# A change to a kernel

A Trainium2 kernel in Tile. Each change is traced through the code before it is run; then its result is given, and at the end why.

## The inputs

From the reference program:

~~~python
D_MODEL = 1024
BATCH = 1
SEQ = 512
DEPTH = 1
CHUNK = 64
N_MEM = 256
N_MIXERS = 3
MIXER_W = D_MODEL
GDN_DK = 128
GDN_DV = 128
GDN_HEADS = MIXER_W // GDN_DV
GDN_KW = GDN_HEADS * GDN_DK
GDN_VW = GDN_HEADS * GDN_DV
GDN_QKV = 2 * GDN_KW + GDN_VW
CONV_K = 4
ML_DQK = 64
ML_DV = 128
ML_HEADS = MIXER_W // ML_DV
ML_KW = ML_HEADS * ML_DQK
ML_VW = ML_HEADS * ML_DV
SB_DH = 64
SB_HEADS = MIXER_W // SB_DH
SB_W = SB_HEADS * SB_DH
SB_BLOCK = 128
MEM_HEADS = 4
MEM_DH = 128
MEM_W = MEM_HEADS * MEM_DH
MIX_W = MIXER_W + MEM_W
GDN_IN = GDN_QKV + GDN_VW + 2 * GDN_HEADS + MEM_W
ML_IN = 2 * ML_KW + 2 * ML_VW + 2 * ML_HEADS + MEM_W
SB_IN = 3 * SB_W + MEM_W
D_FF = -(-8 * D_MODEL // (3 * 256)) * 256
N_GDN = (DEPTH + 2) // N_MIXERS
N_ML = (DEPTH + 1) // N_MIXERS
N_SB = DEPTH // N_MIXERS
EPS = 1e-6
DEPTH_2 = 2
N_HEADS = 16
N_KV_GROUPS = 2
HEADS_PER_GROUP = N_HEADS // N_KV_GROUPS
HEAD_DIM = 64
N_KV_PARTS = 6
N_BRANCH = 3
L_CMP = 32
STRIDE_CMP = 16
L_SLC = 64
def setup_inputs(seed=0):
    out = dict(first_inputs(seed))
    for name, value in second_inputs(seed + 1).items():
        if name != "x":
            out[name + "_2"] = value
    return out
def setup_inputs(seed=0):
    import zlib
    import numpy as np
    out = dict(_drawn_inputs(seed))
    spreads = {}
    factors = {'mem_norm': 8.0,
     'norm_post_mix': 3.124,
     'norm_pre_ffn': 2.921,
     'norm_post_ffn': 4.241,
     'gdn_out_norm': 3.266,
     'a_norm_2': 2.773,
     'a_pw1_b_2': 6.736,
     'a_dw_b_2': 3.74,
     'a_ln_b_2': 7.18,
     'a_pw2_b_2': 4.327,
     'kv_norm_2': 4.971,
     'cmp_pos_k_2': 8.0,
     'cmp_pos_v_2': 3.985,
     'b_norm_2': 8.0}
    for name, (base, spread) in spreads.items():
        noise = np.random.default_rng([zlib.crc32(name.encode()), seed]).standard_normal(out[name].shape)
        drawn = base * np.exp(spread * noise) if base else spread * noise
        out[name] = __import__('jax').numpy.asarray(drawn.astype(out[name].dtype))
    for name, factor in factors.items():
        out[name] = (out[name] * factor).astype(out[name].dtype)
    return out
~~~

## The kernel

This version passes the check below. Parts that the changes do not touch are left out, as marked.

~~~python
from contextlib import ExitStack
import numpy as np
import concourse.bass as bass
import concourse.tile as tile
from concourse import mybir
from concourse._compat import with_exitstack
F32 = mybir.dt.float32
F32R = mybir.dt.float32r
BF16 = mybir.dt.bfloat16
AF = mybir.ActivationFunctionType
ALU = mybir.AluOpType
AX = mybir.AxisListType
PSUM = bass.MemoryType.PSUM
P = 128
S = 512
D = 1024
KD = D // P
FF = 2816
KF = FF // P
NH = 8
NB = S // P
EPS = 1e-6
NEG = -1e30
NQH = 16
CMP = 31
NG = 8
C_PE, C_GP = 3, 1
C_ID, C_TRI, C_DM, C_LV = 0, 128, 256, 512
C_M16, C_I16, C_M32, C_H16, C_EO = 768, 896, 912, 1040, 1072
C_REV, C_I32 = 1074, 1106
C_POS, C_CAUS, C_CPOS, C_CM, C_VA, C_SL = 1138, 1650, 1778, 1810, 1938, 1942
C_ALL = 1958
_VECS = [("norm_pre_mix", 8), ("gdn_conv", 96), ("gdn_out_norm", 1), ("mem_norm", 8), ("norm_post_mix", 8),
# ... lines 34 to 36 left out
VAT = {n: sum(c for _, c in _VECS[:i]) for i, (n, _) in enumerate(_VECS)}
VROWS = sum(c for _, c in _VECS)
def constants():
# ... lines 40 to 49 left out
    hi = (sl.view(np.uint32) & np.uint32(0xFFFFF000)).view(np.float32)
    lo = sl - hi
# ... lines 52 to 57 left out
    for qb in range(NB):
        ok = (16 * np.arange(32)[None, :] + 31 <= qb * P + row) & (np.arange(32)[None, :] < CMP)
        c[:, C_CM + 32 * qb:C_CM + 32 * (qb + 1)] = np.where(ok, 0.0, NEG)
        c[:, C_VA + qb] = qb * P + i >= 31
    c[:, C_CAUS:C_CAUS + P] = np.where(col > row, NEG, 0.0)
    c[:, C_M16:C_M16 + P] = row // 16 == col // 16
    c[:, C_M32:C_M32 + P] = row // 32 == col // 32
# ... lines 65 to 70 left out
HALF = (slice(0, S // 2), slice(S // 2, S))
class Mix:
    def __init__(self, slow=1.0):
        self.clock, self.streams, self.slow = 0.0, [], slow
    def add(self, gen, rank):
        self.streams.append([rank, len(self.streams), gen, self.clock, None])
    def step(self):
        live = sorted(self.streams, key=lambda t: t[:2])
        ok = [t for t in live if t[4] is None or t[4]()]
        if not ok:
            raise RuntimeError("all streams wait")
        now = [t for t in ok if t[3] <= self.clock + 1e-9]
        if not now:
            self.clock = min(t[3] for t in ok)
            return
        t = now[0]
# ... lines 87 to 90 left out
            return
        if callable(got):
            t[4] = got
            return
        t[4] = None
        self.clock += got[0]
        t[3] = self.clock + got[1] * self.slow
    def run(self):
        while self.streams:
            self.step()
@with_exitstack
def body(ctx, tc, I, out, dump=None):
    nc = tc.nc
    dump = dump or (lambda *a: None)
    const = ctx.enter_context(tc.tile_pool(name="const", bufs=1))
    act = ctx.enter_context(tc.tile_pool(name="act", bufs=72))
    wraw = ctx.enter_context(tc.tile_pool(name="wraw", bufs=3))
    whi = ctx.enter_context(tc.tile_pool(name="whi", bufs=4))
    wlo = ctx.enter_context(tc.tile_pool(name="wlo", bufs=4))
    sm = ctx.enter_context(tc.tile_pool(name="sm", bufs=3))
    psm = ctx.enter_context(tc.tile_pool(name="psm", bufs=3, space=PSUM))
    psg = ctx.enter_context(tc.tile_pool(name="psg", bufs=4, space=PSUM))
    pso = ctx.enter_context(tc.tile_pool(name="pso", bufs=1, space=PSUM))
    def slot(name, dt=F32):
        return act.tile([P, S], dt, tag="s", name=name)
    def bank(name):
        return psg.tile([P, S], F32, tag="g", name=name)
    def small(name, w, tag="sm"):
        if tag in ("cpr", "w2", "cht", "ch", "ckt", "cp2"):
            return slot(name)[:, 0:w]
        return sm.tile([P, w], F32, tag=f"{tag}{w}", name=name)
    V, A, T, G = nc.vector, nc.scalar, nc.tensor, nc.gpsimd
    table = [None]
    def lnexp():
        if table[0] != "lnexp":
            tc.keep_in_program_order(A.preload_act_table_set("natural_log_exp_and_others"))
            table[0] = "lnexp"
    def af(o, i, func, **k):
        if func in (AF.Ln, AF.Exp):
            lnexp()
        elif func not in (AF.Copy, AF.Square):
            table[0] = func
        return A.activation(o, i, func, **k)
    lnexp()
    cst = const.tile([P, 256], F32, name="cst")
    nc.scalar.dma_start(out=cst, in_=I["cst"][:, 0:256])
    ident, triu = cst[:, 0:P], cst[:, P:2 * P]
    ones = const.tile([P, P], F32, name="ones")
    V.memset(ones, 1.0)
    onesr = const.tile([P, P], F32R, name="onesr")
    V.tensor_copy(onesr, ones)
    epst = const.tile([P, 1], F32, name="epst")
    V.memset(epst, EPS)
    vecs = const.tile([P, 256], F32, name="vecs")
    for i in range(2):
        rows = slot(f"vrows{i}")
        n = min(P, VROWS - i * P)
        nc.scalar.dma_start(out=rows[0:n, 0:P], in_=I["vec"][i * P:i * P + n, :])
        ps = bank(f"vps{i}")
        T.transpose(ps[:, 0:n], rows[0:n, 0:P], ident[0:n, 0:n])
        A.copy(vecs[:, i * P:i * P + n], ps[:, 0:n])
    def colvec(name, j=0, n=KD):
        at = VAT[name] + j * n
        return vecs[:, at:at + n]
    def split(name, src, scale=None):
        hi, lo = slot(name + "h", F32R), slot(name + "l", F32R)
        if scale is None:
            A.copy(hi, src)
            V.tensor_tensor(lo, src, hi.bitcast(F32), ALU.subtract)
        else:
            af(hi, src, AF.Copy, scale=scale)
            V.scalar_tensor_tensor(lo, src, scale, hi.bitcast(F32), ALU.mult, ALU.subtract)
        return hi, lo
    def weights(name, W, k0, nk, c0, w, pad=None):
        raw = wraw.tile([P, 1024], F32, tag="raw", name=f"{name}_r")
        hi = whi.tile([P, 1024], F32R, tag="hi", name=f"{name}_h")
        lo = wlo.tile([P, 1024], F32R, tag="lo", name=f"{name}_l")
        n = nk * (pad or w)
        raw, hi, lo = (t[:, 0:n].rearrange("p (k c) -> p k c", k=nk) for t in (raw, hi, lo))
        if pad:
            V.memset(raw[:, :, w:pad], 0.0)
        at = 0
        for a, n in [(c0, w)] if isinstance(c0, int) else c0:
            d = nc.sync.dma_start(out=raw[:, :, at:at + n],
                                  in_=W[k0 * P:(k0 + nk) * P, a:a + n].rearrange("(k p) c -> p k c", p=P))
            if len(loaded) < 4:
                tc.keep_in_program_order(d)
            at += n
        A.copy(hi, raw)
        idle = len(loaded) < 3 or name[0:2] in ("wk", "wq", "wv", "wz") or name in on_pool
        (G if idle else V).tensor_tensor(lo, raw, hi.bitcast(F32), ALU.subtract)
        return hi, lo
    def prod(ps, wh, wl, x, first, last):
        xh, xl = x
        T.matmul(ps, wh, xh, start=first, stop=False)
        T.matmul(ps, wh, xl, start=False, stop=False)
        T.matmul(ps, wl, xh, start=False, stop=last)
    def ksplit(kt, cnt):
        n = -(-kt * cnt // 8)
        a = [kt // n + (i < kt % n) for i in range(n)]
        return [(sum(a[:i]), a[i]) for i in range(n)]
    def pairs(c0, n):
        return [(c0 + 256 * i, 2) for i in range(n // 2)] + ([(c0 + 128 * (n - 1), 1)] if n % 2 else [])
    plan, loaded, place = [], {}, {}
    AHEAD = 1
    def planned(name, W, kt, groups, pad=None, w=None):
        place[name] = len(plan)
        for c0, cnt in groups:
            for k0, nk in ksplit(kt, cnt):
                at = c0 if isinstance(c0, int) else [(a, n * P) for a, n in c0]
                plan.append((f"{name}_{c0 if isinstance(c0, int) else 'a'}_{k0}", W, k0, nk, at, w or cnt * P, pad))
    def unit(i, ahead=AHEAD):
        for j in range(i, min(i + 1 + ahead, len(plan))):
            if j not in loaded:
                loaded[j] = weights(*plan[j])
        return loaded[i]
    def dense_g(name, xs, groups, evac, n=S, skip=0):
        kt = len(xs)
        m = sum(c for _, c in groups[:skip])
        u = place[name] + sum(len(ksplit(kt, c)) for _, c in groups[:skip])
        for c0, cnt in groups[skip:]:
            pss = [bank(f"{name}{m + j}") if cnt > 2 else psm.tile([P, S], F32, tag="m", name=f"{name}{m + j}")
                   for j in range(cnt)]
            for k0, nk in ksplit(kt, cnt):
                wh, wl = unit(u)
                u += 1
                for j in range(cnt):
                    for k in range(nk):
                        cs = slice(j * P, (j + 1) * P)
                        prod(pss[j][:, 0:n], wh[:, k, cs], wl[:, k, cs], xs[k0 + k],
                             k0 + k == 0, k0 + k == kt - 1)
                        if k0 + k == kt - 1:
                            evac(m + j, pss[j][:, 0:n])
                        yield 0.65 * n / S, 0.0
            m += cnt
    def dense_half(name, xs, groups, i, pss, half, ahead):
        kt, cnt, hv = len(xs), groups[i][1], HALF[half]
        u = place[name] + sum(len(ksplit(kt, c)) for _, c in groups[:i])
        for k0, nk in ksplit(kt, cnt):
            wh, wl = unit(u, ahead)
            u += 1
            for k in range(nk):
                for j in range(cnt):
                    cs = slice(j * P, (j + 1) * P)
                    prod(pss[j][:, hv], wh[:, k, cs], wl[:, k, cs], [t[:, hv] for t in xs[k0 + k]],
                         k0 + k == 0, k0 + k == kt - 1)
                yield
    def steps(gen, n=None):
        while n is None or n > 0:
            if next(gen, gen) is gen:
                return
            n = n and n - 1
    def seam(close, cover, squares, stats, operand, first):
        steps(close(0))
        squares(0)
        cb = close(1)
        steps(cb, cover)
        stats(0)
        for m in range(4):
            operand(m, 0)
        steps(cb)
        squares(1)
        for m in range(4, KD):
            operand(m, 0)
        fa = first(0)
        steps(fa, 2)
        stats(1)
        steps(fa)
        for m in range(KD):
            operand(m, 1)
        steps(first(1))
    def narrow_g(name, xs, pad, evac):
        ps = psm.tile([P, S], F32, tag="m", name=name)
        wh, wl = unit(place[name])
        for k in range(KD):
            prod(ps[0:pad, :], wh[:, k, 0:pad], wl[:, k, 0:pad], xs[k], k == 0, k == KD - 1)
        evac(ps[0:pad, :])
        yield 5.2, 0.0
    def dense(*a, **k):
        for _ in dense_g(*a, **k):
            pass
    late = {}
    class Sq:
        def __init__(self, name):
            self.name, self.acc, self.r = name, None, None
        def add(self, src, pool=False):
            sq = slot(self.name + "q")
            late[self.name[0:2]] = af(sq, src, AF.Square).ins
            if self.acc is None:
                self.acc = sq
            else:
                (G if pool else V).tensor_tensor(self.acc, self.acc, sq, ALU.add)
        def rstd(self, n=D):
            if self.r is not None:
                return self.r
            ps = pso.tile([P, S], F32, tag="o", name=self.name + "p")
            T.matmul(ps, ones, self.acc, start=True, stop=True)
            r = slot(self.name + "r")
            af(r, ps, AF.Ln, bias=epst, scale=1.0 / n)
            af(r, r, AF.Exp, scale=-0.5)
            self.r = r
            return r
    def ffn_groups():
        return [([(0, 2), (FF, 2)], 4)] + sum([[(256 * j, 2), (FF + 256 * j, 2)] for j in range(1, KF // 2)], [])
    def add_groups(kt):
        return pairs(0, KD) if kt < 16 else pairs(0, 6) + [(6 * P, 1), (7 * P, 1)]
    W, Wb = I["gdn_w_in"], I["b_w_in_2"]
    planned("ab", W, KD, [(4096, 1)], pad=32, w=16)
    for h in range(NH):
        for nm, ct in (("k", 8 + h), ("q", h), ("v", 16 + h), ("z", 24 + h)):
            planned(f"w{nm}{h}", W, KD, [(ct * P, 1)])
    planned("wqm", W, KD, pairs(4112, 4))
    planned("wmk", I["w_mem_kv"], KD, pairs(0, 4))
    place["wmv"] = len(plan)
    for k0 in range(0, KD, 2):
        plan.append((f"wmv{k0}", I["w_mem_kv"], k0, 2, S, S, None))
    planned("wo", I["w_out"], 12, add_groups(12))
    planned("f1", I["w_ffn_in"], KD, ffn_groups())
    planned("f2", I["w_ffn_out"], KF, add_groups(KF))
    pw1_groups = ([([(D, 1), (0, 1), (D + P, 1), (P, 1)], 4)] +
                  sum([[(D + c * P, 1), (c * P, 1)] for c in range(2, KD)], []))
    planned("p1", I["a_pw1_w_2"], KD, pw1_groups)
    pw2_groups = [(0, 4)] + pairs(4 * P, 4)
    planned("p2", I["a_pw2_w_2"], KD, pw2_groups)
    planned("f3", I["ffn_w_in_2"][0], KD, ffn_groups())
    planned("f4", I["ffn_w_out_2"][0], KF, pairs(0, KD))
    planned("kv", I["w_kv_2"], KD, pairs(0, 6))
    planned("gate", Wb, KD, [(D, 1)], pad=64, w=48)
    for m in range(KD):
        planned(f"q{m}", Wb, KD, [(m * P, 1)])
    planned("bo", I["b_w_out_2"], KD, pairs(0, KD))
    planned("f5", I["ffn_w_in_2"][1], KD, ffn_groups())
    planned("f6", I["ffn_w_out_2"][1], KF, add_groups(KF))
    on_pool = {plan[place[n] + i][0] for n in ('f1', 'p1') for i in range(4)}
    g_pre = colvec("norm_pre_mix")
    def rows_normed(name, src, nb, eng):
        res, sums = [], []
        pin = tc.keep_in_program_order if name == "x" else lambda i: i
        for b in range(nb):
            ss = small(f"{name}ss{b}", 2, f"xss{b}")
            tt = []
            for hf in range(2):
                t = slot(f"{name}{b}_{hf}")
                d = eng.dma_start(out=t, in_=src[b * P:(b + 1) * P, hf * S:(hf + 1) * S])
                pin(d)
                s2 = slot(f"{name}q{b}_{hf}")
                if hf:
                    pin(V.scalar_tensor_tensor(s2, t, 1.0, t, ALU.mult, ALU.mult, accum_out=ss[:, 1:2]))
                else:
                    pin(af(s2, t, AF.Square, accum_out=ss[:, 0:1]))
                tt.append(t)
            res.append(tt)
            sums.append(ss)
            if b:
                finish(name, res, sums, pin, b - 1)
        finish(name, res, sums, pin, nb - 1)
        return res
    def finish(name, res, sums, pin, b):
        rm = small(f"{name}r{b}", 1, "xr")
        pin(V.tensor_tensor(rm, sums[b][:, 0:1], sums[b][:, 1:2], ALU.add))
        pin(af(rm, rm, AF.Ln, bias=epst, scale=1.0 / D))
        pin(af(rm, rm, AF.Exp, scale=-0.5))
        for t in res[b]:
            pin(V.tensor_scalar(t, t, rm, None, ALU.mult))
    xn = rows_normed("x", I["x"], NB, nc.sync)
    xs = []
    for c in range(KD):
        ps = bank(f"xt{c}")
        for b in range(NB):
            T.transpose(ps[:, b * P:(b + 1) * P], xn[b][c // 4][:, (c % 4) * P:(c % 4 + 1) * P], ident)
        xs.append(split(f"u0_{c}", ps, g_pre[:, c:c + 1]))
    ab = slot("ab")
    for _ in narrow_g("ab", xs, 32, lambda ps: V.tensor_copy(ab[0:32, :], ps)):
        pass
    ps = bank("abp")
    for c in range(NB):
        T.transpose(ps[:, 16 * c:16 * (c + 1)], ab[0:16, c * P:(c + 1) * P], ident[0:16, 0:16])
    abn = const.tile([P, NB, 2, NH], F32, name="abn")
    A.copy(abn.rearrange("p a b c -> p (a b c)"), ps[:, 0:64])
    dtb = const.tile([P, 2, NH], F32, name="dtb")
# ... lines 371 to 373 left out
    mag = const.tile([P, 64], F32, name="mag")
# ... lines 375 to 377 left out
    l1p = const.tile([P, NB, 2, NH], F32, name="l1p")
    af(l1p.rearrange("p a b c -> p (a b c)"), mag, AF.Ln, bias=1.0)
    gd = const.tile([P, NB, NH], F32, name="gd")
    V.scalar_tensor_tensor(gd, abn[:, :, 0, :], 0.0, l1p[:, :, 0, :], ALU.max, ALU.add)
    lb = const.tile([P, NB, NH], F32, name="lb")
    V.scalar_tensor_tensor(lb, abn[:, :, 1, :], 0.0, l1p[:, :, 1, :], ALU.min, ALU.subtract)
    beta = const.tile([P, NB, NH], F32, name="beta")
# ... lines 385 to 387 left out
    ps = bank("Gp")
    T.matmul(ps[:, 0:32], triu, gd.rearrange("p a b -> p (a b)"), start=True, stop=True)
    T.matmul(ps[:, 32:64], ones, gd.rearrange("p a b -> p (a b)"), start=True, stop=True)
    Gc = const.tile([P, 2, NB, NH], F32, name="Gc")
    A.copy(Gc.rearrange("p x a b -> p (x a b)"), ps[:, 0:64])
    gl = const.tile([P, NB, NH], F32, name="gl")
# ... lines 394 to 403 left out
    def v4(t):
        return t.rearrange("p (c i) -> p c i", i=P)
    def bl(t, c):
        return t[:, c * P:(c + 1) * P]
    def cbc(col):
        return col.unsqueeze(2).to_broadcast([P, NB, P])
# ... lines 410 to 412 left out
    def gdn_proj(h):
        kqv = heads[h]
        def evac(nm, ct):
            def f(_, ps):
                t = slot(f"{nm}{h}")
                if nm != "z":
                    af(t, ps, AF.Copy, scale=cvw[3][:, ct:ct + 1])
                    for d in (1, 2, 3):
                        V.scalar_tensor_tensor(t[:, d:], ps[:, 0:S - d], cvw[3 - d][:, ct:ct + 1], t[:, d:],
                                               ALU.mult, ALU.add)
                af(t, ps if nm == "z" else t, AF.Silu)
                kqv[nm] = t
            return f
        for i, (nm, ct) in enumerate((("k", 8 + h), ("q", h), ("v", 16 + h), ("z", 24 + h))):
# ... lines 427 to 429 left out
    def gdn_head(h):
# ... lines 431 to 436 left out
        for i, nm in enumerate("kqv"):
# ... lines 438 to 452 left out
        af(lr, ss, AF.Ln, bias=epst)
        V.tensor_scalar(lr, lr, -0.5, None, ALU.mult)
        cs = sm.tile([P, 5, NB], F32, tag="cs", name=f"cs{h}")
# ... lines 456 to 467 left out
        for i, (nm, col, mv) in enumerate((("L", aL, kT), ("P", aP, qT))):
# ... lines 469 to 485 left out
        U, PT = mats
# ... lines 487 to 489 left out
        uc = sm.tile([P, NB, 16], F32, tag="uc", name=f"uc{h}")
        V.tensor_reduce(uc, um.rearrange("p (c b i) -> p c i b", b=8, i=16), AX.X, ALU.add)
        xc = sm.tile([P, NB, 16], F32, tag="xc", name=f"xc{h}")
        V.tensor_copy(xc, i16.unsqueeze(1).to_broadcast([P, NB, 16]))
        for i in range(15, 0, -1):
            w = 16 - i
            br = sm.tile([P, NB, 16], F32, tag="br", name=f"br{h}_{i}")
# ... lines 497 to 516 left out
        def times(name, left, right):
            ps = bank(f"{name}{h}")
            for c in range(NB):
                T.matmul(c3(ps[:, 0:P])[:, c], bl(left, c), c3(right)[:, c], start=True, stop=True)
            return ps[:, 0:P]
# ... lines 522 to 526 left out
        XT = slot(f"XU{h}")
# ... lines 528 to 530 left out
        X = slot(f"X{h}")
# ... lines 532 to 540 left out
        py = bank(f"py{h}_2")
# ... lines 542 to 555 left out
        po = pso.tile([P, S], F32, tag="o", name=f"po{h}")
# ... lines 557 to 592 left out
        af(rs, pr, AF.Ln, bias=epst, scale=1.0 / P)
        af(rs, rs, AF.Exp, scale=-0.5)
# ... lines 595 to 601 left out
    def ev_qm(m, ps):
        t = slot(f"qm{m}")
        A.copy(t, ps)
        qm.append(t)
    g_mem = colvec("mem_norm")
    ms, mk, mv = [], [], []
    def ev_mk(m, ps):
        if m % 2 == 0:
            mk.append(slot(f"mk{m}"))
        w = slice(256 * (m % 2), 256 * (m % 2 + 1))
        A.copy(mk[-1][:, w], ps)
    def mem_proj():
# ... lines 614 to 616 left out
        for c2 in range(KD // 2):
# ... lines 618 to 633 left out
        pv2 = [psm.tile([P, S], F32, tag="m", name=f"mv{b}") for b in range(2)]
        for k0 in range(0, KD, 2):
# ... lines 636 to 648 left out
    def mem_head(h):
# ... lines 650 to 681 left out
        po = pso.tile([P, S], F32, tag="o", name=f"mo{h}")
# ... lines 683 to 686 left out
    hT, xr = [], []
# ... lines 688 to 703 left out
    def projections():
        for h in range(NH):
            yield from gdn_proj(h)
        yield from mem_proj()
# ... lines 708 to 714 left out
    mix.run()
    def opener(name, xin, groups, ev):
        cnt = groups[0][1]
        pss = [bank(f"{name}{j}") for j in range(cnt)]
        def first(half):
            yield from dense_half(name, xin, groups, 0, pss, half, half)
            if half:
                for j in range(cnt):
                    ev(j, pss[j])
        return first
    def normed_add(name, xin, g, h_old, g_next, nxt, next_groups, next_evac, hooks={}):
        yv, sy, sn = [], Sq(name + "y"), Sq(name + "n")
        groups = add_groups(len(xin))
        last = groups[-1][1]
        base = KD - last
        def ev(m, ps):
            t = slot(f"{name}v{m}")
            V.tensor_copy(t, ps)
            yv.append(t)
            sy.add(ps)
            if m in hooks:
                hooks[m]()
            if m == base - 1:
                lnexp()
        dense(name, xin, groups[:-1], ev)
        pss = [psm.tile([P, S], F32, tag="m", name=f"{name}{base + j}") for j in range(last)]
        stat = pso.tile([P, S], F32, tag="o", name=name + "st")
        r, sqs = slot(name + "r"), [slot(f"{name}s{j}") for j in range(last)]
        yv += [slot(f"{name}v{base + j}") for j in range(last)]
        nx = [(slot(f"{name}x{m}h", F32R), slot(f"{name}x{m}l", F32R)) for m in range(KD)]
        def squares(half):
            for j in range(last):
                af(sqs[j][:, HALF[half]], pss[j][:, HALF[half]], AF.Square)
        def stats(half):
            hv = HALF[half]
            T.matmul(stat[:, hv], ones, sy.acc[:, hv], start=True, stop=False)
            for j in range(last):
                T.matmul(stat[:, hv], ones, sqs[j][:, hv], start=False, stop=j == last - 1)
            af(r[:, hv], stat[:, hv], AF.Ln, bias=epst, scale=1.0 / D)
            af(r[:, hv], r[:, hv], AF.Exp, scale=-0.5)
        def operand(m, half):
            hv = HALF[half]
            t, hi, lo = (x[:, hv] for x in (yv[m], *nx[m]))
            V.scalar_tensor_tensor(t, pss[m - base][:, hv] if m >= base else t, g[:, m:m + 1], r[:, hv],
                                   ALU.mult, ALU.mult)
            V.tensor_tensor(t, t, h_old[m][:, hv], ALU.add)
            af(hi, t, AF.Copy, scale=g_next[:, m:m + 1])
            V.scalar_tensor_tensor(lo, t, g_next[:, m:m + 1], hi.bitcast(F32), ALU.mult, ALU.subtract)
            if half:
                sn.add(yv[m], True)
        seam(lambda half: dense_half(name, xin, groups, len(groups) - 1, pss, half, 1 - half), 6 // last,
             squares, stats, operand, opener(nxt, nx, next_groups, next_evac(sn)))
        return yv, nx, sn
    def plain_evac(name, h_old, g_next, bias=None):
        hn, nx, sn = [], [], Sq(name + "n")
        def ev(m, ps):
            t = slot(f"{name}v{m}")
            if bias is None:
                V.tensor_tensor(t, ps, h_old[m], ALU.add)
            else:
                V.scalar_tensor_tensor(t, ps, bias[:, m:m + 1], h_old[m], ALU.add, ALU.add)
            hn.append(t)
            if g_next is not None:
                nx.append(split(f"{name}x{m}", t, g_next[:, m:m + 1]))
            sn.add(t)
        return (hn, nx, sn), ev
    def plain_add(name, xin, h_old, g_next):
        res, ev = plain_evac(name, h_old, g_next)
        dense(name, xin, pairs(0, KD), ev)
        return res
    def ffn_evac(name, hid):
        def with_norm(sn):
            gate = {}
            def ev(m, ps):
                j, i = divmod(m, 4)
                if i < 2:
                    t = slot(f"{name}g{m}")
                    V.tensor_tensor(t, ps, sn.rstd(), ALU.mult)
                    af(t, t, AF.Silu)
                    gate[i] = t
                else:
                    t = gate[i - 2]
                    V.tensor_tensor(t, t, ps, ALU.mult)
                    V.tensor_tensor(t, t, sn.rstd(), ALU.mult)
                    hid.append(split(f"{name}s{m}", t))
            evacs[name] = ev
            return ev
        return with_norm
    evacs = {}
    def ffn_in(name, xin, sn):
        hid = []
        dense(name, xin, ffn_groups(), ffn_evac(name, hid)(sn))
        return hid
    g_pm = colvec("norm_post_mix")
    g_pf = colvec("norm_pre_ffn")
    hid = []
    hT, xs, sn = normed_add("wo", ys, g_pm, hT, g_pf, "f1", ffn_groups(), ffn_evac("f1", hid))
    for m in range(KD):
        dump(f"h1_{m}", hT[m])
    dense("f1", xs, ffn_groups(), evacs["f1"], skip=1)
    taps = {}
    def taps_load():
        taps["raw"] = slot("dwr"), slot("dwr2")
        with tc.issue_after(late["f2"]):
            for i, t in enumerate(taps["raw"]):
                nc.scalar.dma_start(out=t[0:31, :], in_=I["a_dw_w_2"][:, i * S:(i + 1) * S])
        taps["rev"] = rev = const.tile([P, 64], F32, name="rev")
        nc.scalar.dma_start(out=rev, in_=I["cst"][:, C_REV:C_REV + 64])
    def taps_make():
        taps["dww"] = dww = const.tile([P, KD, 32], F32, name="dww")
        ps = bank("dwp")
        for c in range(KD):
            T.matmul(ps[:, 32 * c:32 * c + 32], taps["raw"][c // 4][0:31, (c % 4) * P:(c % 4 + 1) * P],
                     taps["rev"][0:31, 0:32], start=True, stop=True)
        A.copy(dww.rearrange("p c d -> p (c d)"), ps[:, 0:256])
        taps["w4"] = w4 = const.tile([P, KD, 4, NG], F32, name="w4")
        for q in range(4):
            for sh in range(4):
                A.copy(w4[32 * sh:32 * sh + 32, :, q, :],
                       dww[32 * q:32 * q + 32].rearrange("p c (g s) -> p c g s", s=4)[:, :, 0:NG, sh])
# ... lines 835 to 841 left out
    sums, glu = {}, {}
    def pw1_evac(sn):
        def ev(m, ps):
            c, isa = m // 2, m % 2
            if not isa:
                t = slot(f"sg{c}")
                V.tensor_tensor(t, ps, sn.rstd(), ALU.mult)
                af(t, t, AF.Sigmoid, bias=b1[:, 8 + c:9 + c])
                sig[c] = t
                return
            t = slot(f"gl{c}")
            V.tensor_tensor(t, ps, sn.rstd(), ALU.mult)
            V.scalar_tensor_tensor(t, t, b1[:, c:c + 1], sig[c], ALU.add, ALU.mult)
            glu[c] = t
        evacs["p1"] = ev
        return ev
    hT, xs, sn = normed_add("f2", hid, g_po, hT, g_a, "p1", pw1_groups, pw1_evac, {2: taps_load, 5: taps_make})
    rev, dww, w4 = taps["rev"], taps["dww"], taps["w4"]
    for m in range(KD):
# ... lines 861 to 865 left out
        for q2 in range(2):
# ... lines 867 to 900 left out
    first = min(c for c in range(C_PE) if c != C_GP)
    def conv_taps(c, two, tap):
# ... lines 903 to 920 left out
        return acc
    def conv_dve(two, cs, tap):
        for c in cs:
            acc = yield from conv_taps(c, two, tap)
# ... lines 925 to 934 left out
    def centred(c, acc):
        cv[c] = acc
        if "s" not in sums:
            sums["s"] = slot("lns")
            V.tensor_copy(sums["s"], acc)
            sums["q"] = Sq("lnq")
        else:
            V.tensor_tensor(sums["s"], sums["s"], acc, ALU.add)
        sums["q"].add(acc)
    mix = Mix()
    mix.add(conv_dve(False, [c for c in range(C_PE) if c != C_GP], 1.2), 0)
# ... lines 946 to 955 left out
    mu, mu2, rl = slot("mu"), slot("mu2"), slot("rl")
    xs = [(slot(f"lx{c}h", F32R), slot(f"lx{c}l", F32R)) for c in range(KD)]
    stat = [psm.tile([P, S], F32, tag="m", name=f"lnst{i}") for i in range(2)]
    def close(half):
        for c in ends:
            for g in range(NG):
                lo, hi = max(4 * g, half * S // 2), (half + 1) * S // 2
                for q in range(4):
                    T.matmul(cps[c][32 * q:32 * q + 32, lo:hi], bds[c][q][:, g, :], x4s[c][q][:, lo - 4 * g:hi - 4 * g],
                             start=g == 0, stop=g == NG - 1)
                yield
    def squares(half):
        hv = HALF[half]
        for c in ends:
            t, q = cv[c][:, hv], csq[c][:, hv]
            V.scalar_tensor_tensor(t, cps[c][:, hv], dwb[:, c:c + 1], sums["k"][:, hv], ALU.add, ALU.subtract)
            af(q, t, AF.Square)
            V.tensor_tensor(sums["s"][:, hv], sums["s"][:, hv], t, ALU.add)
            V.tensor_tensor(sums["q"].acc[:, hv], sums["q"].acc[:, hv], q, ALU.add)
    def stats(half):
        hv = HALF[half]
        T.matmul(stat[0][:, hv], ones, sums["s"][:, hv], start=True, stop=True)
        T.matmul(stat[1][:, hv], ones, sums["q"].acc[:, hv], start=True, stop=True)
        lnexp()
        af(mu[:, hv], stat[0][:, hv], AF.Copy, scale=1.0 / D)
        af(mu2[:, hv], mu[:, hv], AF.Square)
        V.scalar_tensor_tensor(mu2[:, hv], stat[1][:, hv], 1.0 / D, mu2[:, hv], ALU.mult, ALU.subtract)
        af(rl[:, hv], mu2[:, hv], AF.Ln, bias=epst)
        af(rl[:, hv], rl[:, hv], AF.Exp, scale=-0.5)
    def operand(c, half):
        hv = HALF[half]
        t, hi, lo = (x[:, hv] for x in (cv[c], *xs[c]))
        V.tensor_tensor(t, t, mu[:, hv], ALU.subtract)
        V.scalar_tensor_tensor(t, t, lng[:, c:c + 1], rl[:, hv], ALU.mult, ALU.mult)
        af(t, t, AF.Silu, bias=lnb[:, c:c + 1])
        A.copy(hi, t)
        V.tensor_tensor(lo, t, hi.bitcast(F32), ALU.subtract)
    g_f0 = colvec("ffn_norm_2", 0)
    res, ev = plain_evac("p2", hT, g_f0, b2)
    seam(close, 8, squares, stats, operand, opener("p2", xs, pw2_groups, ev))
    dense("p2", xs, pw2_groups, ev, skip=1)
    hT, xs, sn = res
    for m in range(KD):
        dump(f"h3_{m}", hT[m])
    hid = ffn_in("f3", xs, sn)
    g_kv = colvec("kv_norm_2")
    hT, xs, sn = plain_add("f4", hid, hT, g_kv)
    for m in range(KD):
        dump(f"h4_{m}", hT[m])
    kv, xq = [], []
    def ev_kv(m, ps):
        t = slot(f"kv{m}")
        V.tensor_tensor(t, ps, sn.rstd(), ALU.mult)
        kv.append(t)
    g_b = colvec("b_norm_2")
    atab = [slot("atab0"), slot("atab1")]
    with tc.issue_after(late["f4"]):
        for i in range(2):
            w = min(S, C_ALL - C_POS - i * S)
            nc.scalar.dma_start(out=atab[i][:, 0:w], in_=I["cst"][:, C_POS + i * S:C_POS + i * S + w])
    posr = atab[0]
    at = lambda c, n: atab[1][:, c - C_CAUS:c - C_CAUS + n]
    caus, cpos, va, slp = at(C_CAUS, P), at(C_CPOS, 32), at(C_VA, NB), at(C_SL, NQH)
    cmsk = at(C_CM, 4 * 32).rearrange("p (a b) -> p a b", b=32)
    causb = const.tile([P, P], BF16, name="causb")
    V.tensor_copy(causb, caus)
    identb = const.tile([P, P], BF16, name="identb")
    V.tensor_copy(identb, ident)
    cmt = const.tile([P, S], BF16, name="cmt")
    cm4, ps = slot("cm4"), bank("cmt")
# ... lines 1026 to 1029 left out
    def kv_proj():
        yield from dense_g("kv", xs, pairs(0, 6), ev_kv)
    def q_operands():
        for m in range(KD):
            xq.append(split(f"bx{m}", hT[m], g_b[:, m:m + 1]))
            yield 0.0, 1
    def keys(name, kf, g, pos, mk_tile):
        gs = slice(64 * g, 64 * g + 64)
        k1, ke, ko = (mk_tile(f"{name}{x}") for x in ("1", "e", "o"))
        n = kf.shape[-1]
        A.copy(k1[0:64, 0:n], kf[gs])
        A.copy(k1[64:128, 0:n], kf[gs])
        kh = k1[gs, 0:n].bitcast(F32)
        V.tensor_tensor(ke[0:64, 0:n], kf[gs], kh, ALU.subtract)
        V.tensor_tensor(ko[64:128, 0:n], kf[gs], kh, ALU.subtract)
        A.copy(ke[64:128, :], pos[64:128, :])
        A.copy(ko[0:64, :], pos[0:64, :])
        return k1, (ke, ko)
    K, VN, Kc = {}, {}, {}
    KB = [slot(f"KB{i}", F32R).rearrange("p (g b k) -> p g b k", g=2, b=2) for i in range(3)]
# ... lines 1050 to 1063 left out
    VC = slot("VC").rearrange("p (g a b) -> p g a b", g=2, a=2)
    def compress():
# ... lines 1066 to 1105 left out
        ps = bank("cht")
# ... lines 1107 to 1113 left out
        ps = bank("ckt")
# ... lines 1115 to 1119 left out
        for g in range(2):
            k1, k2 = keys(f"Kc{g}", ckt, g, cpos, lambda n: sm.tile([P, 32], F32R, tag="kc" + n[-1], name=n))
# ... lines 1122 to 1127 left out
        ps = bank("cvn")
# ... lines 1129 to 1137 left out
    gate = const.tile([P, NB, 3, NQH], F32, name="gate")
    def gates():
        gt = slot("gt")
        yield from narrow_g("gate", xq, 64,
                            lambda ps: V.tensor_tensor(gt[0:64, :], ps, sn.rstd()[0:64, :], ALU.mult))
        af(gt[0:64, :], gt[0:64, :], AF.Sigmoid)
        gates_at.append(gt)
    gates_at = []
    def gates_turn():
        yield lambda: len(gates_at) > 0
        yield 0.0, 0.7
        gt = gates_at[0]
        ps = bank("gtp")
        for c in range(NB):
            T.transpose(ps[:, 48 * c:48 * c + 48], gt[0:48, c * P:(c + 1) * P], ident[0:48, 0:48])
        A.copy(gate.rearrange("p a b c -> p (a b c)"), ps[:, 0:192])
        V.tensor_tensor(gate[:, :, 0, :], gate[:, :, 0, :], va.unsqueeze(2).to_broadcast([P, NB, NQH]), ALU.mult)
        gates_at.append(True)
    Q = {}
    def ev_q(m, ps):
        qf = slot(f"qf{m}")
        V.scalar_tensor_tensor(qf, ps, 0.125, sn.rstd(), ALU.mult, ALU.mult)
        for i in range(2):
            h = 2 * m + i
            a, b = (slice(0, 64), slice(64, 128))[::1 if i == 0 else -1]
            q1, q2 = slot(f"Q1_{h}", F32R), slot(f"Q2_{h}", F32R)
            A.copy(q1[a], qf[a])
            V.tensor_tensor(q1[b], qf[a], q1[a].bitcast(F32), ALU.subtract)
            A.copy(q2[a], qf[a])
            V.tensor_scalar(q2[b], posr[b], 0.0, slp[b, h:h + 1], ALU.mult, ALU.add)
            Q[h] = q1, q2
    yo = [None] * KD
    def scores(ps, h, k1, k2, qb, mask, msl):
        qs = slice(qb * P, (qb + 1) * P)
        T.matmul(ps, Q[h][0][:, qs], k1, start=True, stop=False)
        T.matmul(msl, identb, mask, start=False, stop=False)
        T.matmul(ps, Q[h][1][:, qs], k2, start=False, stop=True)
# ... lines 1175 to 1178 left out
        ps = bank(f"cs{h0}")
        T.matmul(ps, identb, cmt, start=True, stop=False)
# ... lines 1181 to 1186 left out
        ps = bank(f"cq{h0}")
# ... lines 1188 to 1201 left out
        ps = bank(f"cpT{h0}")
# ... lines 1203 to 1246 left out
        for i, parts in enumerate(kplan):
# ... lines 1248 to 1259 left out
    def pair(p):
        yield lambda: p < 3 or p - 3 in done
        outs = [[], []]
        for i in range(2):
# ... lines 1264 to 1267 left out
        po = pso.tile([P, S], F32, tag="o", name=f"ao{p}")
        T.matmul(po, VC[:, g, p % 2, :], pct[p // 2], start=True, stop=False)
        for j in range(8):
            for i in range(2):
                br, kb, rhs = outs[i][j]
                T.matmul(po[64 * i:64 * i + 64, kb * P:S], VN[br][:, kb * P + 64 * g:kb * P + 64 * g + 64], rhs,
                         start=False, stop=j == 7)
            yield 0.6, 0.1
        yo[p] = split(f"yo{p}", po)
        done.add(p)
    def queries():
        yield lambda: len(xq) == KD
        yield from gates()
        for m in range(KD):
            yield lambda m=m: m < 2 or m - 2 in done
            yield from dense_g(f"q{m}", xq, [(m * P, 1)], lambda _, ps, m=m: ev_q(m, ps))
    mix = Mix(2.5)
    for i in range(4):
        mix.add(quad(i), 2 * i + 0.5)
    for p in range(KD):
        mix.add(pair(p), p)
    mix.add(kv_proj(), -1)
    mix.add(q_operands(), -2)
    mix.add(compress(), -3)
    mix.add(long_keys(), -2.5)
    mix.add(gates_turn(), -2.7)
    mix.add(queries(), 40)
    mix.run()
    for m in range(KD):
        dump(f"yo_{m}", yo[m][0].bitcast(F32))
    g_f1 = colvec("ffn_norm_2", 1)
    hT, xs, sn = plain_add("bo", yo, hT, g_f1)
    for m in range(KD):
        dump(f"h5_{m}", hT[m])
    hid = ffn_in("f5", xs, sn)
    g_fin = colvec("final_norm_2")
    groups = add_groups(KF)
    (hn, _, sn), ev = plain_evac("f6", hT, None)
    def ev_g(m, ps):
        ev(m, ps)
        V.tensor_scalar(hn[m], hn[m], g_fin[:, m:m + 1], None, ALU.mult)
    dense("f6", hid, groups[:-1], ev_g)
    lnexp()
    fps = psm.tile([P, S], F32, tag="m", name="f67")
    hn.append(slot("f6v7"))
    fsq, fst = slot("f6q7"), pso.tile([P, 8], F32, tag="o", name="fin")
    rf = small("rf", 4, "rf")
    def finish_half(half):
        hv, t, q = HALF[half], hn[KD - 1][:, HALF[half]], fsq[:, HALF[half]]
        V.tensor_tensor(t, fps[:, hv], hT[KD - 1][:, hv], ALU.add)
        af(q, t, AF.Square)
        V.tensor_scalar(t, t, g_fin[:, KD - 1:KD], None, ALU.mult)
        yield
        for b in (2 * half, 2 * half + 1):
            T.matmul(fst[:, 2 * b:2 * b + 2], bl(sn.acc, b), ones[:, 0:2], start=True, stop=False)
            T.matmul(fst[:, 2 * b:2 * b + 2], bl(fsq, b), ones[:, 0:2], start=False, stop=True)
        rv = rf[:, 2 * half:2 * half + 2]
        af(rv, fst[:, 4 * half:4 * half + 4].rearrange("p (b x) -> p b x", x=2)[:, :, 0], AF.Ln, bias=epst,
           scale=1.0 / D)
        af(rv, rv, AF.Exp, scale=-0.5)
        for b in (2 * half, 2 * half + 1):
            for hf in range(2):
# ... lines 1330 to 1335 left out
                else:
                    V.tensor_scalar(o, ps, rf[:, b:b + 1], None, ALU.mult)
                (nc.sync, nc.scalar)[hf].dma_start(out=out[b * P:(b + 1) * P, hf * S:(hf + 1) * S], in_=o)
            yield
    steps(dense_half("f6", hid, groups, len(groups) - 1, [fps], 0, 1))
    fa, cb = finish_half(0), dense_half("f6", hid, groups, len(groups) - 1, [fps], 1, 0)
    steps(fa, 1)
    for _ in range(2):
        steps(cb, 6)
        steps(fa, 1)
    steps(cb)
    steps(finish_half(1))
_NAMES = [
    "x", "mem", "w_mem_kv", "w_out", "w_ffn_in", "w_ffn_out", "gdn_w_in", "gdn_a_log", "gdn_dt_bias", "a_pw1_w_2",
# ... lines 1350 to 1352 left out
_KEEP = {"ffn_w_in_2", "ffn_w_out_2"}
def host_arrays(inputs):
    arrays = {}
    for name in _NAMES:
        a = np.ascontiguousarray(inputs[name])
        if name not in _KEEP and a.ndim > 1 and a.shape[0] == 1:
            a = a.reshape(a.shape[1:])
        arrays[name] = a
    arrays["vec"] = np.concatenate([np.asarray(inputs[n]).reshape(-1, P) for n, _ in _VECS])
    arrays["cst"] = constants()
    return arrays
def kernel(**inputs):
# ... lines 1365 to 1368 left out
    for name, a in host_arrays(inputs).items():
        arrays[f"in_{name}"] = a
        aps[name] = nc.dram_tensor(f"in_{name}", a.shape, mybir.dt.from_np(a.dtype), kind="ExternalInput").ap()
    out = nc.dram_tensor("out_0", (S, D), F32, kind="ExternalOutput").ap()
# ... lines 1373 to 1377 left out
~~~

## The check

Each version is built for the chip and then run in the instruction-level simulator with its race detector on. The run must end, and the outputs must be finite and agree with the reference within bounds. A version can fail by a data race, a semaphore race, a deadlock, NaN or inf, wrong values, a read of memory that it has not written, or a refusal by the build. The simulator fills memory that was never written with NaN and refuses most reads of bytes that still belong to an earlier tile. Tile gives a tile its slot at its first write; tiles of one tag take their slots in the order in which the code first writes them, while other ready work may be reordered; a deadlock over slots is found when the kernel is built.

## Change 1, to the kernel above

~~~diff
--- before.py
+++ after.py
@@ -104,15 +104,15 @@
     dump = dump or (lambda *a: None)
     const = ctx.enter_context(tc.tile_pool(name="const", bufs=1))
     act = ctx.enter_context(tc.tile_pool(name="act", bufs=72))
-    wraw = ctx.enter_context(tc.tile_pool(name="wraw", bufs=3))
-    whi = ctx.enter_context(tc.tile_pool(name="whi", bufs=4))
-    wlo = ctx.enter_context(tc.tile_pool(name="wlo", bufs=4))
+    wts = ctx.enter_context(tc.tile_pool(name="wts", bufs=11))
     sm = ctx.enter_context(tc.tile_pool(name="sm", bufs=3))
     psm = ctx.enter_context(tc.tile_pool(name="psm", bufs=3, space=PSUM))
     psg = ctx.enter_context(tc.tile_pool(name="psg", bufs=4, space=PSUM))
     pso = ctx.enter_context(tc.tile_pool(name="pso", bufs=1, space=PSUM))
     def slot(name, dt=F32):
         return act.tile([P, S], dt, tag="s", name=name)
+    def wide(name, dt=F32):
+        return wts.tile([P, 1024], dt, tag="w", name=name)
     def bank(name):
         return psg.tile([P, S], F32, tag="g", name=name)
     def small(name, w, tag="sm"):
@@ -162,9 +162,7 @@
             V.scalar_tensor_tensor(lo, src, scale, hi.bitcast(F32), ALU.mult, ALU.subtract)
         return hi, lo
     def weights(name, W, k0, nk, c0, w, pad=None):
-        raw = wraw.tile([P, 1024], F32, tag="raw", name=f"{name}_r")
-        hi = whi.tile([P, 1024], F32R, tag="hi", name=f"{name}_h")
-        lo = wlo.tile([P, 1024], F32R, tag="lo", name=f"{name}_l")
+        raw, hi, lo = wide(f"{name}_r"), wide(f"{name}_h", F32R), wide(f"{name}_l", F32R)
         n = nk * (pad or w)
         raw, hi, lo = (t[:, 0:n].rearrange("p (k c) -> p k c", k=nk) for t in (raw, hi, lo))
         if pad:
@@ -202,7 +200,7 @@
     def unit(i, ahead=AHEAD):
         for j in range(i, min(i + 1 + ahead, len(plan))):
             if j not in loaded:
-                loaded[j] = weights(*plan[j])
+                loaded[j] = plan[j]() if callable(plan[j]) else weights(*plan[j])
         return loaded[i]
     def dense_g(name, xs, groups, evac, n=S, skip=0):
         kt = len(xs)
@@ -269,6 +267,90 @@
     def dense(*a, **k):
         for _ in dense_g(*a, **k):
             pass
+    QORDER = (1, 5, 6, 2, 7, 3, 4)
+    def seven_planned(name, W, c1, c2):
+        at, raws = len(plan), {}
+        def load(key, k0, c):
+            t = raws[key] = wide(f"{name}_{key}")
+            nc.sync.dma_start(out=t.rearrange("p (k c) -> p k c", k=4),
+                              in_=W[k0 * P:(k0 + 4) * P, c:c + 256].rearrange("(k p) c -> p k c", p=P))
+        def parts(key, nm):
+            raw, hi, lo = raws[key], wide(f"{name}_{nm}h", F32R), wide(f"{name}_{nm}l", F32R)
+            A.copy(hi, raw)
+            V.tensor_tensor(lo, raw, hi.bitcast(F32), ALU.subtract)
+            return [t.rearrange("p (k c) -> p k c", k=4) for t in (hi, lo)]
+        def add(o, a, b):
+            V.tensor_tensor(raws[o], raws[a], raws[b], ALU.add)
+        def q1():
+            load("11", 0, c1)
+            load("21", 0, c2)
+            load("22", 4, c2)
+            return parts("11", "q1")
+        def q5():
+            raws["s"] = wide(f"{name}_s")
+            add("s", "21", "22")
+            load("12", 4, c1)
+            return parts("s", "q5")
+        def q6():
+            add("s", "s", "11")
+            return parts("s", "q6")
+        def q7():
+            add("21", "21", "11")
+            return parts("21", "q7")
+        def q3():
+            add("s", "s", "12")
+            return parts("s", "q3")
+        plan.extend([q1, q5, q6, lambda: parts("12", "q2"), q7, q3, lambda: parts("22", "q4")])
+        return at
+    def seven_operands(name, x, g, r, res):
+        hv = HALF
+        for q in QORDER:
+            res[q] = []
+        def parts(q, k, src):
+            o = slot(f"{name}o{q}_{k}", F32R)
+            res[q].append(o)
+            A.copy(o[:, hv[0]], src)
+            V.tensor_tensor(o[:, hv[1]], src, o[:, hv[0]].bitcast(F32), ALU.subtract)
+        for k in range(4):
+            n = []
+            for m in (k, k + 4):
+                t = slot(f"{name}n{m}")
+                V.scalar_tensor_tensor(t, x[m], g[:, m:m + 1], r, ALU.mult, ALU.mult)
+                n.append(t)
+            x11, x12, x21, x22 = n[0][:, hv[0]], n[0][:, hv[1]], n[1][:, hv[0]], n[1][:, hv[1]]
+            yield
+            t = {}
+            for i, q in enumerate((5, 6, 7, 4)):
+                if i % 2 == 0:
+                    ts = slot(f"{name}t{q}_{k}")
+                t[q] = ts[:, hv[i % 2]]
+            V.tensor_tensor(t[5], x11, x12, ALU.subtract)
+            V.scalar_tensor_tensor(t[6], t[5], -1.0, x22, ALU.mult, ALU.subtract)
+            yield
+            V.tensor_tensor(t[7], x22, x12, ALU.subtract)
+            V.scalar_tensor_tensor(t[4], t[6], -1.0, x21, ALU.mult, ALU.subtract)
+            yield
+            parts(1, k, x11)
+            parts(5, k, t[5])
+            yield
+            parts(6, k, t[6])
+            parts(2, k, x21)
+            yield
+            parts(7, k, t[7])
+            parts(3, k, x22)
+            yield
+            parts(4, k, t[4])
+            yield
+    def seven(name, at, ops, evac):
+        for n, q in enumerate(QORDER):
+            wh, wl = unit(at + n)
+            ps = psm.tile([P, S], F32, tag="m", name=f"{name}_{q}") if n % 2 else bank(f"{name}_{q}")
+            for i in range(2):
+                cs = slice(i * P, (i + 1) * P)
+                for k in range(4):
+                    prod(ps[:, HALF[i]], wh[:, k, cs], wl[:, k, cs], [ops[q][k][:, hv] for hv in HALF],
+                         k == 0, k == 3)
+            evac(q, ps)
     late = {}
     class Sq:
         def __init__(self, name):
@@ -291,7 +373,11 @@
             self.r = r
             return r
     def ffn_groups():
-        return [([(0, 2), (FF, 2)], 4)] + sum([[(256 * j, 2), (FF + 256 * j, 2)] for j in range(1, KF // 2)], [])
+        return [([(256 * j, 2), (FF + 256 * j, 2)], 4) for j in range(N_EIGHT)]
+    N_EIGHT, sevens = 2, {}
+    def ffn_planned(name, W):
+        planned(name, W, KD, ffn_groups())
+        sevens[name] = [seven_planned(f"{name}_{j}", W, 256 * j, FF + 256 * j) for j in range(N_EIGHT, KF // 2)]
     def add_groups(kt):
         return pairs(0, KD) if kt < 16 else pairs(0, 6) + [(6 * P, 1), (7 * P, 1)]
     W, Wb = I["gdn_w_in"], I["b_w_in_2"]
@@ -305,21 +391,21 @@
     for k0 in range(0, KD, 2):
         plan.append((f"wmv{k0}", I["w_mem_kv"], k0, 2, S, S, None))
     planned("wo", I["w_out"], 12, add_groups(12))
-    planned("f1", I["w_ffn_in"], KD, ffn_groups())
+    ffn_planned("f1", I["w_ffn_in"])
     planned("f2", I["w_ffn_out"], KF, add_groups(KF))
     pw1_groups = ([([(D, 1), (0, 1), (D + P, 1), (P, 1)], 4)] +
                   sum([[(D + c * P, 1), (c * P, 1)] for c in range(2, KD)], []))
     planned("p1", I["a_pw1_w_2"], KD, pw1_groups)
     pw2_groups = [(0, 4)] + pairs(4 * P, 4)
     planned("p2", I["a_pw2_w_2"], KD, pw2_groups)
-    planned("f3", I["ffn_w_in_2"][0], KD, ffn_groups())
+    ffn_planned("f3", I["ffn_w_in_2"][0])
     planned("f4", I["ffn_w_out_2"][0], KF, pairs(0, KD))
     planned("kv", I["w_kv_2"], KD, pairs(0, 6))
     planned("gate", Wb, KD, [(D, 1)], pad=64, w=48)
     for m in range(KD):
         planned(f"q{m}", Wb, KD, [(m * P, 1)])
     planned("bo", I["b_w_out_2"], KD, pairs(0, KD))
-    planned("f5", I["ffn_w_in_2"][1], KD, ffn_groups())
+    ffn_planned("f5", I["ffn_w_in_2"][1])
     planned("f6", I["ffn_w_out_2"][1], KF, add_groups(KF))
     on_pool = {plan[place[n] + i][0] for n in ('f1', 'p1') for i in range(4)}
     g_pre = colvec("norm_pre_mix")
@@ -796,22 +882,76 @@
                     t = gate[i - 2]
                     V.tensor_tensor(t, t, ps, ALU.mult)
                     V.tensor_tensor(t, t, sn.rstd(), ALU.mult)
-                    hid.append(split(f"{name}s{m}", t))
+                    hid.append(t)
             evacs[name] = ev
             return ev
         return with_norm
     evacs = {}
-    def ffn_in(name, xin, sn):
-        hid = []
-        dense(name, xin, ffn_groups(), ffn_evac(name, hid)(sn))
-        return hid
+    class Parts:
+        def __init__(self, name, tiles, ahead=3):
+            self.name, self.tiles, self.made, self.ahead = name, tiles, [], ahead
+        def __len__(self):
+            return len(self.tiles)
+        def __getitem__(self, k):
+            while len(self.made) < min(k + 1 + self.ahead, len(self.tiles)):
+                m = len(self.made)
+                t = self.tiles[m]
+                self.made.append(split(f"{self.name}{m}", t))
+            return self.made[k]
+    def ffn_in(name, xin, x, g, sn, hid, first):
+        ev, ops = ffn_evac(name, hid)(sn), {}
+        if first:
+            ev = evacs[name]
+            r = sn.rstd()
+            make = seven_operands(name, x, g, r, ops)
+        else:
+            dense(name, xin, ffn_groups()[:1], ev)
+            r = sn.rstd()
+            make = seven_operands(name, x, g, r, ops)
+        for _ in dense_g(name, xin, ffn_groups(), ev, skip=1):
+            steps(make, 1)
+        steps(make)
+        for j, at in enumerate(sevens[name], N_EIGHT):
+            v = {}
+            def to(nm):
+                v[nm] = slot(f"{name}{nm}{j}")
+                return v[nm]
+            def evac(q, ps):
+                a, b = HALF
+                if q == 1:
+                    A.copy(to("e"), ps)
+                elif q == 5:
+                    A.copy(to("p"), ps)
+                elif q == 6:
+                    V.tensor_tensor(to("u"), ps, v["e"], ALU.add)
+                elif q == 2:
+                    t = to("g")
+                    V.tensor_tensor(t, ps, v["e"], ALU.add)
+                    af(t, t, AF.Silu)
+                elif q == 7:
+                    V.tensor_tensor(to("w"), ps, v["u"], ALU.add)
+                    V.tensor_tensor(v["u"], v["u"], v["p"], ALU.add)
+                    V.tensor_tensor(v["p"], v["w"], v["p"], ALU.add)
+                elif q == 3:
+                    t = v["u"]
+                    V.tensor_tensor(t, ps, t, ALU.add)
+                    af(t, t, AF.Silu)
+                else:
+                    V.tensor_tensor(v["w"], ps, v["w"], ALU.add)
+                    for i in range(2):
+                        t = slot(f"{name}s{j}_{i}")
+                        V.scalar_tensor_tensor(t[:, a], v["w"][:, HALF[i]], -1.0, v["g"][:, HALF[i]], ALU.mult, ALU.mult)
+                        V.scalar_tensor_tensor(t[:, b], v["p"][:, HALF[i]], -1.0, v["u"][:, HALF[i]], ALU.mult, ALU.mult)
+                        hid.append(t)
+            seven(f"{name}_{j}", at, ops, evac)
+        return Parts(name + "s", hid)
     g_pm = colvec("norm_post_mix")
     g_pf = colvec("norm_pre_ffn")
     hid = []
     hT, xs, sn = normed_add("wo", ys, g_pm, hT, g_pf, "f1", ffn_groups(), ffn_evac("f1", hid))
     for m in range(KD):
         dump(f"h1_{m}", hT[m])
-    dense("f1", xs, ffn_groups(), evacs["f1"], skip=1)
+    hid = ffn_in("f1", xs, hT, g_pf, sn, hid, True)
     taps = {}
     def taps_load():
         taps["raw"] = slot("dwr"), slot("dwr2")
@@ -997,7 +1137,7 @@
     hT, xs, sn = res
     for m in range(KD):
         dump(f"h3_{m}", hT[m])
-    hid = ffn_in("f3", xs, sn)
+    hid = ffn_in("f3", xs, hT, g_f0, sn, [], False)
     g_kv = colvec("kv_norm_2")
     hT, xs, sn = plain_add("f4", hid, hT, g_kv)
     for m in range(KD):
@@ -1299,7 +1439,7 @@
     hT, xs, sn = plain_add("bo", yo, hT, g_f1)
     for m in range(KD):
         dump(f"h5_{m}", hT[m])
-    hid = ffn_in("f5", xs, sn)
+    hid = ffn_in("f5", xs, hT, g_f1, sn, [], False)
     g_fin = colvec("final_norm_2")
     groups = add_groups(KF)
     (hn, _, sn), ev = plain_evac("f6", hT, None)
~~~

### Trace

1. The hunks, in order.
 - Pools: `wraw` (3), `whi` (4) and `wlo` (4) become one pool `wts`, tag "w", 11 bufs. `wide` makes a [128,1024] tile there, and `weights` uses it.
 - `unit` calls a plan entry if it is callable.
 - New `seven_planned`, `seven_operands` and `seven` bring new "w" tiles, new act slots of tag "s", and PSUM tiles from `psm`/`bank`.
 - `ffn_groups` now returns two groups of 4. `ffn_planned` appends nine sevens per FFN, for j=2..10.
 - `ffn_evac` appends unsplit tiles, and `Parts` splits them lazily.
 - `ffn_in` is rewritten with new arguments, and the f1, f3 and f5 calls follow.

2. Space. The old pools held 3+4+4 = 11 tiles of 4 KiB per partition, and the new pool holds 11 of the same size. `act` stays at 72. Nothing grows.

3. Plan indices. `planned("f1")` makes two groups. `ksplit(8,4)` gives n=4 with nk=2, so there are 8 tuple entries, then 9×7 callables. `on_pool` reads `plan[place['f1']+i][0]` for i<4, and all four are tuples. p1's first group also has four tuples. `N_EIGHT` is bound before the first call of `ffn_groups`. `dense_g(..., skip=1)` starts at place+4 with m=4. Its last unit, place+7, prefetches place+8, which is `q1` of j=2. The last q4 of j=10 prefetches f2's first tuple. The indices agree.

4. Can the "w" tag run out and lock? Live tiles are counted in trace order for one seven.
 - `q1` is made while the previous unit's hi and lo still wait for matmuls: 2, plus raws 11, 21, 22, plus two parts = 7. The earlier matmuls then leave 5.
 - `q5` adds s, 12, hi, lo: 9. The q1 matmul leaves 7.
 - `q6` adds 2: 9, then 7. `q2` likewise: 9, then 7.
 - `q7` executes `add("21", "21", "11")`, the last use of 11, so 6+2 = 8. After q2's matmul and the end of 21, 22, s, 12 and q7's pair remain: 5.
 - `q3` then reaches 7, and `q4` is lower still.
 The maximum is 9 of 11.

5. The same question for the retained half passes. `dense_half` keeps the units of a group for the second half. `opener` on f1, p1 or p2 holds four units: 8 tiles, and 9 while the fourth is being made (6+raw+hi+lo). The closing wo group has `ksplit(12,2)` = 3 units. Its half 0 prefetches one more: 6+3 = 9. `steps(cb)` finishes before `first(0)` takes the next units. In half 1 the prefetch happens at the last unit, when only two old tiles are live. f2 and f6 have 3 units from `ksplit(22,1)`. kv beside gate and q formerly fitted 4 hi tiles; three live units plus a new one make 9. No count passes 11, so there is no slot cycle here.

6. Who writes the weight raws? `load` fills 4×256 = 1024 columns, the whole tile. "11" is K rows 0..511 at c1, "21" the same rows at c2, "12" rows 512..1023 at c1, "22" those rows at c2. `raws["s"]` is written first by `add("s","21","22")`. 21 is overwritten only in `q7`, after s has taken it. 11 is last needed there. 12 is used by q2 and by q3's add, both after its load in `q5`. Every read has an earlier writer.

7. The algebra. Let a,b,c,d = blocks 11,12,21,22 as output×K, and x11..x22 as K-half×token-half. The operands are t5=x11−x12, t6=−t5−x22=x12−x11−x22, t7=x22−x12, t4=−t6−x21=x11−x12+x22−x21. The products are P1=a·x11, P5=(c+d)t5, P6=(a+c+d)t6, P2=b·x21, P7=(a+c)t7, P3=(a+b+c+d)x22, P4=d·t4.
 - g = P2+P1 = a·x11+b·x21, the gate for tokens 0..255.
 - u = P6+P1+P5+P3: P1+P5+P6 = −(c+d)x22+a·x12−a·x22, and adding P3 gives a·x12+b·x22. Correct.
 - w = P7+P6+P1 = −c·x11+d(x12−x11−x22). With P4 it is −c·x11−d·x21, the negated up projection.
 - p = w+P5 = −c·x12−d·x22, also negated.
 The final `scalar_tensor_tensor(..., -1.0, ..., ALU.mult, ALU.mult)` turns both signs back.

8. Is the in-place order in `evac` right? At q==7, w is formed from the old u, then `v["u"]` gains p, then `v["p"]` takes w+p. That is the order step 7 needs. q6 precedes q7 and q3, and q2 writes g before q4, by `QORDER`. In `t[:, a]`, `HALF[i]` selects channel block i and a, b are token halves. `seven` writes channel block i to `ps[:, HALF[i]]`, so the layout matches.

9. Operands. `parts` writes hi into columns 0..255 and the remainder into 256..511 of an F32R tile. `seven` passes both halves as `x`. `n[0]` is tile k and `n[1]` tile k+4, matching the K halves of rows k·128 in `load`. The normalisation is x·g·r, with r from `sn.rstd()`. For f1, `x` is `hT` returned as `yv`, complete after `operand(m,1)`. For f3 and f5 it is `hn`. The products need no further r, and `evac` applies none.

10. PSUM. Two accumulation groups share a bank, but i=0 ends with k==3 before i=1 starts. The Trainium skill's PSUM page says `first_mm` clears written-bits over the bank, not data; nothing adds to the first half again. The whole-bank read follows both halves. Each vector instruction has one PSUM input, so the rule against two is kept. All matmul outputs are F32.

11. Does `ffn_in` lose gates when it rebuilds `ev`? With `first`, `ffn_evac(name, hid)(sn)` replaces `evacs["f1"]` with an empty `gate`. The opener had already run m=0..3, consuming its gates and appending two tiles to the same `hid`. The new `ev` begins at m=4 with i=0, so nothing is lost. The final length is 4+18 = 22 = KF.

12. Act slots, 72. During group 1: hT 8, xs 16, r 1, up to 28 operand tiles, hid 2 to 4, gates 2, working n and ts about 4: about 63. xs and r end with that group. At j=10: hid 20, operands 28, hT 8, work tiles up to 5, one or two outputs: about 63. After the sevens the operands are done, and `Parts` makes 44 split tiles while the 22 sources go one by one: 44+8 plus a few sources. That is the state the old split left for f2, so the seam's slots see no new load. `make` takes one step per yield: 28 steps against 32 yields, and `steps(make)` ends the remainder before any `ops` read.

13. `Parts` supports `len` and integer indexing, the only uses in `dense_g`, `dense_half` and `add_groups`. The first index 0 makes four entries, and index 21 is bounded by `len(self.tiles)`. `Sq.add` already repeats one tile name, so a repeated "f1g4" is no new kind of name.

14. Precision. Sums of up to four blocks enter the products, each split hi plus remainder with only the low×low term dropped. Cancellation costs a small factor over the original three-product form. The check's bound is not given, so a small risk stays.

15. Weighing. No fault follows from the printed lines. The riskiest new access is the shared 11-slot "w" ring, whose five raws stay live across several prefetched parts. It peaks at 9, because `add("21", "21", "11")` ends 11 before q7's pair is made. The forecast is a pass, with small doubt over numerical bounds and act slots in the partly left-out stages.

Verdict before the run: it passes the check (chance of passing: 86 in 100).

### Result

The version passed the check. It also gave the right result on a Trainium2 chip.

## Why change 1 passed

A near version deadlocked:

~~~text
DeadlockException: Deadlock detected!
Tile p1_01_14363 (needed by I-14371, InstActivation from kernel.py::133) is waiting for a slot of tag 's' of pool 'act' (bufs=68); all of that tag's slots are held by K001_13804, K00e_13805, K00o_13806, K011_13994, K01e_13995, K01o_13996, K101_13949, K10e_13950, K10o_13951, K111_14033, K11e_14034, K11o_14035, KB0_13497, KB1_13498, KB2_13499, Kz0_0_13872, Kz0_1_13873, Kz1_0_13893, Kz1_1_13894, Q1_1_14065, Q1_3_14151, Q2_1_14066, Q2_3_14152, VC_13500, atab0_13480, atab1_13481, bx0h_13502, bx0l_13503, bx1h_13526, bx1l_13527, bx2h_13542, bx2l_13543, bx3h_13572, bx3l_13573, bx4h_13620, bx4l_13621,  [cut]
[cut]
~~~

From that version to this one (the hunks that bear on the fault; 5 others are left out):

~~~diff
--- before.py
+++ after.py
@@ -104,8 +104,6 @@
     dump = dump or (lambda *a: None)
     const = ctx.enter_context(tc.tile_pool(name="const", bufs=1))
-    act = ctx.enter_context(tc.tile_pool(name="act", bufs=68))
-    wraw = ctx.enter_context(tc.tile_pool(name="wraw", bufs=5))
-    whi = ctx.enter_context(tc.tile_pool(name="whi", bufs=4))
-    wlo = ctx.enter_context(tc.tile_pool(name="wlo", bufs=4))
+    act = ctx.enter_context(tc.tile_pool(name="act", bufs=72))
+    wts = ctx.enter_context(tc.tile_pool(name="wts", bufs=11))
     sm = ctx.enter_context(tc.tile_pool(name="sm", bufs=3))
     psm = ctx.enter_context(tc.tile_pool(name="psm", bufs=3, space=PSUM))
@@ -114,4 +112,6 @@
     def slot(name, dt=F32):
         return act.tile([P, S], dt, tag="s", name=name)
+    def wide(name, dt=F32):
+        return wts.tile([P, 1024], dt, tag="w", name=name)
     def bank(name):
         return psg.tile([P, S], F32, tag="g", name=name)
@@ -163,7 +163,5 @@
         return hi, lo
     def weights(name, W, k0, nk, c0, w, pad=None):
-        raw = wraw.tile([P, 1024], F32, tag="raw", name=f"{name}_r")
-        hi = whi.tile([P, 1024], F32R, tag="hi", name=f"{name}_h")
-        lo = wlo.tile([P, 1024], F32R, tag="lo", name=f"{name}_l")
+        raw, hi, lo = wide(f"{name}_r"), wide(f"{name}_h", F32R), wide(f"{name}_l", F32R)
         n = nk * (pad or w)
         raw, hi, lo = (t[:, 0:n].rearrange("p (k c) -> p k c", k=nk) for t in (raw, hi, lo))
@@ -274,11 +272,9 @@
         at, raws = len(plan), {}
         def load(key, k0, c):
-            t = raws[key] = wraw.tile([P, 1024], F32, tag="raw", name=f"{name}_{key}")
+            t = raws[key] = wide(f"{name}_{key}")
             nc.sync.dma_start(out=t.rearrange("p (k c) -> p k c", k=4),
                               in_=W[k0 * P:(k0 + 4) * P, c:c + 256].rearrange("(k p) c -> p k c", p=P))
         def parts(key, nm):
-            hi = whi.tile([P, 1024], F32R, tag="hi", name=f"{name}_{nm}h")
-            lo = wlo.tile([P, 1024], F32R, tag="lo", name=f"{name}_{nm}l")
-            raw = raws[key]
+            raw, hi, lo = raws[key], wide(f"{name}_{nm}h", F32R), wide(f"{name}_{nm}l", F32R)
             A.copy(hi, raw)
             V.tensor_tensor(lo, raw, hi.bitcast(F32), ALU.subtract)
@@ -292,5 +288,5 @@
             return parts("11", "q1")
         def q5():
-            raws["s"] = wraw.tile([P, 1024], F32, tag="raw", name=f"{name}_s")
+            raws["s"] = wide(f"{name}_s")
             add("s", "21", "22")
             load("12", 4, c1)
~~~

The easiest place to break was the act pool. The near version declared `act` with `bufs=68`. Its build stopped because tile `p1_01_14363` wanted a tag "s" slot while all were held. Printed holders include K001, K00e, Q1_1, KB0, VC, atab0 and bx0h. These are tiles of the attention stage, not of the new FFN products. The printed list is cut, and the code that makes `p1_01` is among the lines left out. The exact cycle of waits is therefore not named here.

The passing version keeps `bufs=72` there, the number that the unchanged kernel also has.

What pays for those four slots is the "w" ring. The near version gave 5+4+4 = 13 tiles of 4 KiB to weights and 68×2 KiB to act: 52+136 = 188 KiB. The passing one gives 11×4+72×2 = 44+144 = 188 KiB. Through `wide`, raw, hi and lo tiles share the 11. One seven holds at most nine of them by the printed code: three raws and q1's pair, then `s`, "12" and q5's pair.

The rule that decides comes from the message: a tile waits while every slot of its tag is held, and the build refuses a wait that cannot end. The five other hunks are not printed. The near version never reached a run, so what they change was not run there.

The trace in hindsight. Step 2 decided it: act stays at 72, and the weight tiles stay at 11. Step 4 adds the ring's peak of 9, and the recount agrees. Its 7 at q3 is one too many: `add("s", "s", "12")` is the last use of 12, so 22, s, q7's pair and q3's pair make 6, which leaves the peak as it is.

Step 15 is false in its cause: "It peaks at 9, because `add("21", "21", "11")` ends 11 before q7's pair is made". The 9 is already reached at q5, q6 and q2. If 11 stayed live, q7 would hold 7+2 = 9, no more.

Step 12 counted about 63 slots, but only in the FFN. It did not look at attention, where the near version ran out. Its stages are partly left out, as step 15 admits. Step 5's line on kv beside gate and q rested on the earlier fit.

The pass settles step 14's numerical doubt for this check's inputs, and the slot doubt for this build.

To carry over. When a change trades slots between pools, check the pool that gives them up at the stage that holds most of its tag, even where the edit leaves that stage alone. Here that was `act` in attention, not in the new FFN code.
